# A change to a kernel

A Trainium2 kernel in Tile. Each change is traced through the code before it is run; then its result is given, and at the end why.

## The inputs

From the reference program:

~~~python
D_MODEL = 1024
BATCH = 1
SEQ = 512
DEPTH = 1
CTX_LEN = 256
GRID_W = 64
D_MIX = D_MODEL
HEAD_DIM = 64
D_POOL = D_MIX // 4
D_RWKV = (D_MIX - D_POOL) // 2
D_HGRN = D_MIX - D_POOL - D_RWKV
POOL_WINDOWS = (2, 4, 8, 16)
N_POOL_GROUPS = len(POOL_WINDOWS)
POOL_GROUP = D_POOL // N_POOL_GROUPS
H_RWKV = D_RWKV // HEAD_DIM
H_HGRN = D_HGRN // HEAD_DIM
LORA_W = 64
LORA_A = 64
N_DIR = 2
HGRN_CHUNK = 32
D_RWKV_IN = 3 * D_RWKV + N_DIR * (LORA_W + LORA_A)
D_IN = D_POOL + D_RWKV_IN + 2 * D_HGRN + N_DIR * D_HGRN + D_MIX
ALPHA = float((2 * DEPTH) ** 0.25)
BETA = float((8 * DEPTH) ** -0.25)
LN_EPS = 1e-5
GN_EPS = 64e-5
RMS_EPS = 1e-6
DEPTH_2 = 2
N_EVEN = (DEPTH_2 + 1) // 2
N_ODD = DEPTH_2 // 2
A_GROUPS = 4
A_GROUP_DIM = 128
A_WIDTH = A_GROUPS * A_GROUP_DIM
A_CHUNK = 128
B_HEADS = 4
B_HEAD_DIM = 128
B_WIDTH = B_HEADS * B_HEAD_DIM
B_CONV = 3
GDN_CHUNK = 64
AB_IN = 2 * A_WIDTH + 4 * B_WIDTH + 4 * B_HEADS
AB_MIX = A_WIDTH + B_WIDTH
C_HEADS = 8
EPS = 1e-6
def setup_inputs(seed=0):
    out = dict(first_inputs(seed))
    for name, value in second_inputs(seed + 1).items():
        if name != "x":
            out[name + "_2"] = value
    return out
def setup_inputs(seed=0):
    import zlib
    import numpy as np
    out = dict(_drawn_inputs(seed))
    spreads = {}
    factors = {'mod_b': 3.302,
     'pool_scale': 3.834,
     'rwkv_w_up': 3.036,
     'rwkv_a0': 8.0,
     'rwkv_gn_g': 6.697,
     'rwkv_gn_b': 8.0,
     'hgrn_norm_g': 6.357,
     'ada_b_2': 2.745,
     'norm1_g_2': 4.426,
     'norm2_g_2': 3.226,
     'a_ln_g_2': 8.0,
     'a_ln_b_2': 27.29,
     'b_norm_g_2': 8.0,
     'mla_q_norm_g_2': 8.0,
     'mla_kv_norm_g_2': 8.0,
     'final_g_2': 8.055}
    for name, (base, spread) in spreads.items():
        noise = np.random.default_rng([zlib.crc32(name.encode()), seed]).standard_normal(out[name].shape)
        drawn = base * np.exp(spread * noise) if base else spread * noise
        out[name] = jnp.asarray(drawn.astype(out[name].dtype))
    for name, factor in factors.items():
        out[name] = (out[name] * factor).astype(out[name].dtype)
    return out
~~~

## The kernel

This version passes the check below. Parts that the changes do not touch are left out, as marked.

~~~python
from contextlib import ExitStack, contextmanager
from itertools import chain
import numpy as np
import concourse.bass as bass
import concourse.tile as tile
from concourse import mybir
F32 = mybir.dt.float32
F32R = mybir.dt.float32r
AF = mybir.ActivationFunctionType
ALU = mybir.AluOpType
PSUM = bass.MemoryType.PSUM
DM = 1024
KB = 4
NL, NC_, NT = 512, 256, 768
ALPHA = float(2.0 ** 0.25)
CTX, LAT = (0, 256), (256, 512)
RS = 4, 3
# ... lines 18 to 22 left out
def _vec_spec():
# ... lines 24 to 28 left out
    off, out = 0, {}
# ... lines 30 to 33 left out
VEC, NVEC = _vec_spec()
# ... lines 35 to 37 left out
def _consts():
# ... lines 39 to 53 left out
    for d in range(2):
# ... lines 55 to 59 left out
        for b in (1, 2, 4, 8, 16):
            sh, th = s5 // b % 2, t5 // b % 2
# ... lines 62 to 91 left out
def _pack(c):
    off, spec, arrs = 0, {}, []
# ... lines 94 to 99 left out
CON, CONST = _consts()
# ... lines 101 to 160 left out
class B:
# ... lines 162 to 165 left out
        self.wp = ctx.enter_context(tc.tile_pool(name="wp", bufs=3))
# ... lines 167 to 170 left out
    def banks(self, **spec):
        with self.tc.tile_pool(name="ps", bufs=1, space=PSUM, reuse_waits="tile") as ps:
# ... lines 173 to 175 left out
    def stream(self, n, raw, split):
        with self.tc.tile_pool(name="st" + n, bufs=1, reuse_waits="tile") as pool:
# ... lines 178 to 188 left out
    def C(self, n, a=0, b=None):
        off, w = CON[n]
        if off >= NCON:
            off -= NCON
            return self.con1[:, off + a:off + (w if b is None else b)]
        return self.con[:, off + a:off + (w if b is None else b)]
    def cc(self, j):
        return self.C("cc", j, j + 1)
    def V(self, n, j=0, k=1):
        off, w = VEC[n]
# ... lines 199 to 201 left out
    def psum(self, tag, shape=(128, 512)):
        return self.ps.tile(list(shape), F32, tag=tag, name=tag, bufs=self.spec[tag])
    def mm(self, st="m"):
# ... lines 205 to 208 left out
        raw = pool.tile([128, KB, 128], F32, tag="raw", name="raw", bufs=nr)
        nc.sync.dma_start(raw[:, :nk], src)
        hi = pool.tile([128, KB, 128], F32R, tag="whi", name="whi", bufs=ns)
# ... lines 212 to 215 left out
    def dense(self, w, m, hh, hl, segs, nk=8, w0=0, st="m", cut=512):
# ... lines 217 to 241 left out
        for n, c0 in (("cv", 0), ("cv2", 2)):
# ... lines 243 to 247 left out
    def ada(self, s, c0, w, g, nb, out, bias, st="m"):
# ... lines 249 to 253 left out
                t = pool.tile([128, 512], F32, tag="raw", name="raw", bufs=nr)
# ... lines 255 to 257 left out
        ev = pool.tile([128, 512], F32, tag="raw", name="adaev", bufs=nr)
# ... lines 259 to 269 left out
        self.nc.scalar.activation(x, x, AF.Exp, scale=-1.0)
        self.nc.scalar.activation(x, x, AF.Ln, bias=1.0)
        self.nc.scalar.activation(x, x, AF.Exp, scale=-1.0)
    def rsqrt_bc(self, out, pieces, scale, eps):
        nc = self.nc
        for o, ps in pieces:
            nc.scalar.activation(o, ps, AF.Ln, bias=self.cc(eps), scale=scale)
        nc.scalar.activation(out, out, AF.Exp, scale=-0.5)
# ... lines 278 to 291 left out
        c0, cn = seg
# ... lines 293 to 299 left out
    def layer_norm(self, x, seg, v, tmp):
        nc = self.nc
        c0, cn = seg
        mu = self.acc_end(v, cn, tmp)
        v = self.psum("mv")
        for k in range(8):
            X = x[:, k, c0:c0 + cn]
# ... lines 307 to 321 left out
        return (self.hp.tile([128, 8, NT], F32R, tag="hh", name="hh"),
                self.hp.tile([128, 8, NT], F32R, tag="hl", name="hl"))
    def split(self, hh, hl, x):
        self.nc.scalar.copy(hh, x)
        self.nc.vector.tensor_tensor(hl, x, hh.bitcast(F32), op=ALU.subtract)
    def rms_stats(self, x, nk, segs, pool, out, scale, tag="sq"):
        nc = self.nc
        pieces = []
        for c0, cn in segs:
# ... lines 331 to 336 left out
        c0, c1 = min(c for c, _ in segs), max(c + n for c, n in segs)
# ... lines 338 to 340 left out
        C = slice(seg[0], seg[0] + seg[1])
# ... lines 342 to 347 left out
    def block1(self):
# ... lines 349 to 353 left out
        hh, hl = self.htiles()
        with tc.tile_pool(name="b1a", bufs=2) as pool, self.banks(mv=6, mi=2), self.stream("i", 12, 1):
            xr = pool.tile([128, 8, NT], F32, name="x0", bufs=1)
# ... lines 357 to 367 left out
        self.hh, self.hl = hh, hl
        with ExitStack() as ctx:
# ... lines 370 to 373 left out
            self.f1 = ctx.enter_context(tc.tile_pool(name="f1", bufs=1))
            self.f2 = ctx.enter_context(tc.tile_pool(name="f2", bufs=2))
# ... lines 376 to 413 left out
                pass
            self.late()
            for j in (4, 7):
                gated(j, self.last[j])
# ... lines 418 to 424 stand in the diff
            tmp = lambda n: pool.tile([128, 512], F32, name=n)
            for m in range(8):
                nc.gpsimd.tensor_scalar(xr[:, m, 256:], xr[:, m, 256:], ALPHA, None, op0=ALU.mult)
            def context():
                yield from self.norm_h(0, 0, CTX, self.stats(xr, CTX, tmp), hh, hl, tmp)
            def tail(seg, v):
                rstd = yield from self.layer_norm(xr, seg, v, tmp)
                c0, cn = seg
                v = self.psum("mv")
                for m in range(8):
                    x = xr[:, m, c0:c0 + cn]
                    nc.vector.scalar_tensor_tensor(x, x, self.V("ln_g", m), rstd, op0=ALU.mult, op1=ALU.mult)
                    nc.scalar.activation(x, x, AF.Identity, bias=self.V("ln_b", m))
                    self.acc_sq(v, m, x, tmp)
                    yield
                yield from self.norm_h(0, 0, seg, v, hh, hl, tmp)
            self.residual(d["w_out"], lambda m, si: mod[:, 16 + m, 0:1], hh, hl, HALVES, tail=tail, tmp=tmp,
# ... lines 442 to 447 stand in the diff
        pool, nr, _ = self.streams["m"]
        sg, e = (pool.tile([128, NL], F32, tag="raw", name=n, bufs=nr) for n in ("sg", "se"))
        nc.scalar.copy(sg, o)
        nc.vector.tensor_scalar(e, o, SIG_MIN, None, op0=ALU.max)
# ... lines 452 to 454 left out
    def pool_branch(self):
        nc = self.nc
        for j in range(2):
            o, = self.dense(self.d["w_in"], j, self.hh, self.hl, (LAT,))
            u = self.f1.tile([128, 8, 64], F32, tag="tw", name="pu")
            uf = u.rearrange("p r t -> p (r t)")
            nc.scalar.copy(uf, o)
            cs = self.f1.tile([128, 8, 64], F32, tag="G", name="pcs")
            for r in range(8):
                nc.vector.tensor_tensor_scan(cs[:, r], self.C("ones", 0, 64), u[:, r], 0.0, op0=ALU.mult, op1=ALU.add)
            tot = self.f1.tile([128, 8, 64], F32, tag="km", name="ptot")
            for g in range(2):
# ... lines 467 to 469 left out
                if right:
                    nc.gpsimd.tensor_copy(tot[P, :, 64 - right:], cs[P, :, 63:64].broadcast_to([64, 8, right]))
                nc.gpsimd.tensor_copy(tot[P, :, 0:left + 1], cs[P, :, right:right + left + 1])
                nc.vector.tensor_tensor(tot[P, :, left + 1:64 - right], cs[P, :, left + 1 + right:],
                                        cs[P, :, 0:63 - left - right], op=ALU.subtract)
# ... lines 475 to 480 left out
            pw = self.f2.tile([128, 128], F32, tag="xs", name="pw")
# ... lines 482 to 489 left out
    def conv3(self, pss, segs, out, w, off=0):
        nc = self.nc
        for (c0, cn), o in zip(segs, pss):
# ... lines 493 to 498 left out
    def shift3(self, m, segs, out, off=0):
# ... lines 500 to 530 left out
        nc.scalar.activation(kk, k, AF.Copy, scale=self.V("rwkv_k_k", p))
# ... lines 532 to 535 left out
        for c0, cn in (LAT, CTX):
# ... lines 537 to 543 left out
        for dd in range(2):
# ... lines 545 to 564 left out
        self.late = readout
    def rwkv_unit(self, p, dd, r, k, v, kk, y, pb):
        nc, tc = self.nc, self.tc
        f1 = self.f1
# ... lines 569 to 571 left out
        for nm, src, up, hb in (("w", self.xw, self.wup, "rwkv_w0"), ("a", self.xa, self.aup, "rwkv_a0")):
# ... lines 573 to 583 left out
        nc.scalar.activation(e, g, AF.Exp, scale=CDEC)
        nc.scalar.activation(g, g, AF.Exp, scale=-CDEC)
# ... lines 586 to 593 left out
        for cps in halves:
# ... lines 595 to 598 left out
            for c, n, q in runs:
                for h in range(2):
                    H = slice(64 * h, 64 * h + 64)
                    cs, Q = slice(c, c + n), slice(q, q + n)
# ... lines 603 to 633 left out
        order = ((0, 1, 2), (0, 1, 2)) if dd == 0 else ((1, 0, 2), (2, 1, 0))
        for half in range(2):
            pre = self.rwkv_pre(halves[half], dd, bk, ars[half], v)
# ... lines 637 to 644 left out
            self.late = self.rwkv_out(dd, outs, pre, ars[half], y)
    def rwkv_pre(self, cps, dd, bk, ar, v):
# ... lines 647 to 651 left out
        for i, cp in enumerate(cps):
            na = 2 if cp >= 2 else 1
            sc = self.psum("rsc", (128, 2, 2, 2, 64))
# ... lines 655 to 657 left out
            for q in range(2):
                nc.vector.tensor_tensor(scs[:, i, q, :, 0:na], sc[:, q, :, 0:na],
                                        scm[:, :, 0:na].broadcast_to([128, 2, na, 64]), op=ALU.mult)
        c32 = self.f1.tile([128, 3, 2, 32], F32, name="rc32")
        for i in range(4):
            R, q, j = slice(32 * i, 32 * i + 32), 1 - i // 2, i % 2
            eng = nc.gpsimd.tensor_copy if i == 3 else nc.scalar.copy
            eng(c32[R], scs[R, :, q, :, 0, 32 * j:32 * j + 32])
        for i, cp in enumerate(cps):
            tp = self.psum("rsc", (128, 4, 128))
            for q in range(2):
                nc.tensor.transpose(tp[:, q], bk[:, cp, 2 * q:2 * q + 2, :].rearrange("p a t -> p (a t)"), self.C("ident"))
            nc.tensor.transpose(tp[:, 2], v[:, cp * 128:cp * 128 + 128], self.C("ident"))
            nc.scalar.copy(bkt[:, i], tp[:, 0:2])
            nc.scalar.copy(uv[0:64, i, 0], tp[0:64, 2])
# ... lines 673 to 679 stand in the diff
        S, D_ = (0, 1) if dd == 0 else (1, 0)
        quads = ((64, 0), (0, 1))
        for u in range(6):
            for R, q in quads:
                rs, rd = slice(R + 32 * S, R + 32 * S + 32), slice(R + 32 * D_, R + 32 * D_ + 32)
                nc.tensor.matmul(ps[rd, 0, u], scs[rs, u // 2, q, u % 2, 0, 32 * D_:32 * D_ + 32], t[rs, u],
                                 start=True, stop=True, tile_position=(R + 32 * S, R + 32 * D_))
        for R, q in quads:
            rs, rd = slice(R + 32 * S, R + 32 * S + 32), slice(R + 32 * D_, R + 32 * D_ + 32)
            eng = nc.vector.tensor_copy if q else nc.scalar.copy
            eng(w[rd], ps[rd, 0])
            nc.scalar.copy(tt[rs, :, 32 * S:32 * S + 32], x[rs])
            nc.gpsimd.memset(tt[rd, :, 32 * S:32 * S + 32], 0.0)
            nc.scalar.copy(tt[rd, :, 32 * D_:32 * D_ + 32], x[rd])
        for u in range(6):
            for R, q in quads:
                rs, rd = slice(R + 32 * S, R + 32 * S + 32), slice(R + 32 * D_, R + 32 * D_ + 32)
                nc.tensor.matmul(ps[rs, 1, u], w[rd, u], x[rd, u],
                                 start=True, stop=True, tile_position=(R + 32 * D_, R + 32 * S))
        for R, q in quads:
            rs = slice(R + 32 * S, R + 32 * S + 32)
            if q:
                nc.vector.tensor_scalar(tt[rs, :, 32 * D_:32 * D_ + 32], ps[rs, 1], -1.0, None, op0=ALU.mult)
# ... lines 703 to 744 stand in the diff
        nc = self.nc
        scs, bkt, uv, nt = pre
        bh = slice(64, 128) if q == 0 else slice(0, 64)
        kh = slice(0, 64) if q == 0 else slice(64, 128)
        HS = (slice(0, 64), slice(64, 128))
        pe = self.f1.tile([128, 64], F32, name="pe")
        nc.gpsimd.tensor_scalar(pe, st, ecol, None, op0=ALU.mult)
        ch = self.psum("rch", (128, 4, 128))
        for h, H in enumerate(HS):
            nc.tensor.matmul(ch[bh, 0, H], scs[kh, i, q, h, 0, :], uv[kh, i, q, H], start=True, stop=False)
            nc.tensor.matmul(ch[bh, 0, H], ar[:, 2 * i + q, h, 0, :], st, start=False, stop=True)
        xs = self.f2.tile([128, 128], F32, name="xs")
        nc.scalar.copy(xs[bh], ch[bh, 0])
        for h, H in enumerate(HS):
            nc.tensor.matmul(ch[bh, 1, H], nt[bh, 2 * i + h], xs[bh, H], start=True, stop=True)
        nc.vector.tensor_scalar(uv[bh, i, q], ch[bh, 1], -1.0, None, op0=ALU.mult)
        for h, H in enumerate(HS):
            nc.tensor.matmul(ch[H, 2, 0:64], bkt[:, i, q, H], uv[:, i, q, H], start=True, stop=True)
        st2 = self.f1.tile([128, 64], F32, tag="rS", name="rS", bufs=8)
        nc.vector.scalar_tensor_tensor(st2, ch[:, 2, 0:64], ecol, pe, op0=ALU.mult, op1=ALU.add)
        return st2
    def rwkv_out(self, dd, outs, pre, ar, y):
        def emit():
            nc = self.nc
            scs, bkt, uv, nt = pre
            c0 = min(o[0] for o in outs)
            n = 64 * len(outs)
            yp = self.psum("rsc")
            for c, i, q, st in outs:
                T = slice(64 * (c - c0), 64 * (c - c0) + 64)
                for h in range(2):
                    H = slice(64 * h, 64 * h + 64)
# ... lines 777 to 798 left out
    def hgrn_pair(self, p):
        nc = self.nc
        f1, f2 = self.f1, self.f2
# ... lines 802 to 806 left out
        for (c0, cn), o in zip((LAT, CTX), self.dense(self.d["w_in"], 16 + p, self.hh, self.hl, (LAT, CTX), st="f")):
            nc.scalar.copy(ft[:, c0:c0 + cn], o[:, :cn])
        for c0, n in ((2, 4), (0, 2)):
# ... lines 810 to 813 left out
        oa = f1.tile([128, NL], F32, name="hoa")
        for dd in range(2):
# ... lines 816 to 852 left out
    def hgrn_unit(self, p, dd, q, it, z, oa):
        nc = self.nc
        f1, f2 = self.f1, self.f2
# ... lines 856 to 859 left out
        nc.scalar.activation(gf, gf, AF.Exp, scale=-1.0)
        nc.scalar.activation(gf, gf, AF.Ln, scale=rom, bias=rom)
# ... lines 862 to 877 left out
        order = (0, 1, 2, 3, 4, 5) if dd == 0 else (1, 0, 5, 4, 3, 2)
        for n, c in enumerate(order):
            if c >= 2:
# ... lines 881 to 885 left out
                J = 128 * (j - j0)
                for h in range(2):
                    H = slice(64 * h, 64 * h + 64)
                    sc = self.psum("mf")
                    for l in range(6):
                        for i in range(4):
                            T = slice(J + 32 * i, J + 32 * i + 32)
# ... lines 893 to 906 left out
                    for i in range(4):
                        R = slice(32 * i, 32 * i + 32)
                        nc.gpsimd.tensor_copy(sct[R, h, R], rd[R])
                    for i in (0, 64):
                        sb, tb = (i, i + 32) if dd == 0 else (i + 32, i)
                        nc.scalar.copy(sct[sb:sb + 32, h, tb:tb + 32], sc[sb:sb + 32, 192:224])
                    sb, tb = (0, 64) if dd == 0 else (64, 0)
                    nc.scalar.copy(sct[sb:sb + 64, h, tb:tb + 64], sc[sb:sb + 64, 224:288])
# ... lines 915 to 917 left out
                op = self.psum("mf")
                nc.tensor.matmul(op[:, :128], s, qe, start=True, stop=False)
                for h in range(2):
                    H = slice(64 * h, 64 * h + 64)
                    nc.tensor.matmul(op[H, :128], it[:, c, H], sct[:, h], start=False, stop=True)
                O = oa[:, 128 * j:128 * j + 128]
                if dd == 0:
                    nc.scalar.copy(O, op[:, :128])
                else:
                    nc.vector.tensor_tensor(O, op[:, :128], O, op=ALU.add)
            if n < 5:
                tp = self.psum("mf", (128, 4, 128))
                nc.tensor.transpose(tp[:, 0], kd[:, c], self.C("ident"))
                kt = f2.tile([128, 128], F32, name="hkt")
                nc.scalar.copy(kt, tp[:, 0])
                nc.tensor.matmul(tp[:, 1], kt, it[:, c], start=True, stop=True)
                s2 = f2.tile([128, 128], F32, name="hS")
                nc.gpsimd.memset(s2, 0.0)
                for h in range(2):
                    H = slice(64 * h, 64 * h + 64)
                    nc.vector.scalar_tensor_tensor(s2[H, H], s[H, H], ge[H, c:c + 1], tp[H, 1, H], op0=ALU.mult, op1=ALU.add)
# ... lines 939 to 947 stand in the diff
                self.residual(d["ab_w_out"], self.gcol(0, 2), hh, hl, groups, tmp=tmp,
                              tail=lambda seg, v: self.norm_h(0, 1, seg, v, hh, hl, tmp))
            self.tap("x2", xr)
            self.ffn(0, hh, hl, both, groups, lambda tmp: lambda seg, v: self.norm_h(1, 0, seg, v, hh, hl, tmp))
            self.tap("x3", xr)
        hh, hl = self.mla(hh, hl)
        with self.banks(mm=6, mv=2):
            with tc.tile_pool(name="nh", bufs=2, reuse_waits="tile") as pool, self.stream("r", *RS):
# ... lines 956 to 958 left out
            self.tap("x4", xr)
            self.ffn(1, hh, hl, (LAT,), HALVES, lambda tmp: lambda seg, v: self.final(seg, v, tmp))
    def gcol(self, l, gate):
        return lambda m, si: self.m2[l][:, 8 * gate + m, si:si + 1]
    def final(self, seg, v, tmp):
        nc, xr = self.nc, self.xr
        c0, cn = seg
        rstd = tmp("rstd")[:, :cn]
        self.rsqrt_bc(rstd, [(rstd, self.acc_end(v, cn, tmp))], 1.0 / (32 * DM), 1)
        yield
        for m in range(8):
            x = xr[:, m, c0:c0 + cn]
            nc.vector.scalar_tensor_tensor(x, x, self.V("final_g_2", m), rstd, op0=ALU.mult, op1=ALU.mult)
            nc.sync.dma_start(self.d["out"][:, m, c0 - 256:c0 - 256 + cn], x)
            yield
# ... lines 974 to 977 left out
        a = self.xp.tile([128, 8], F32, tag="na", name="na", bufs=3)
# ... lines 979 to 985 left out
    def residual(self, w, gcol, hh, hl, groups, nk=8, w0=0, tail=None, tmp=None, square=True, fill=None, per=1):
        nc = self.nc
        fill = fill or iter(())
        for segs in groups:
            v = self.psum("mv") if tail else None
            for m in range(8):
# ... lines 992 to 995 left out
                for j in ((m - 1,) if 0 < m < 7 else (6, 7) if m else ()):
                    if tail:
                        X = self.xr[:, j, segs[0][0]:sum(segs[0])]
# ... lines 999 to 1005 left out
    def ffn(self, l, hh, hl, segs, groups, tail):
        nc, tc, d = self.nc, self.tc, self.d
        with tc.tile_pool(name="ff", bufs=1, reuse_waits="tile") as fp, tc.tile_pool(name="ft", bufs=2, reuse_waits="tile") as tp, \
                self.stream("r", *RS):
            at = {"sq": "fc0", "ht": "fc1", "ce": "ce", "rstd": "rstd"}
# ... lines 1011 to 1033 left out
    def D(self, spec, tile_, n, a=0, b=None):
        off, w = spec[n]
        return tile_[:, off + a:off + (w if b is None else b)]
    def ab_mixer(self, hh, hl):
        nc, tc, d = self.nc, self.tc, self.d
        both = (LAT, CTX)
        W = d["ab_w_in"]
        with ExitStack() as ctx:
# ... lines 1042 to 1044 left out
            f1 = self.f1 = ctx.enter_context(tc.tile_pool(name="g1", bufs=1, reuse_waits="tile"))
            f2 = self.f2 = ctx.enter_context(tc.tile_pool(name="g2", bufs=2, reuse_waits="tile"))
# ... lines 1047 to 1058 left out
            for (c0, cn), o in zip(both, pss):
                C = slice(c0, c0 + cn)
                nc.scalar.activation(la[0:64, C], o[0:64, :cn], AF.Abs, bias=dtb)
                nc.vector.tensor_scalar(t[0:64, C], o[0:64, :cn], dtb, 0.0, op0=ALU.add, op1=ALU.max)
                nc.vector.tensor_scalar(AB[64:128, C], o[64:128, :cn], SIG_MIN, None, op0=ALU.max)
            self.sigmoid(AB[64:128])
            nc.scalar.activation(la[0:64], la[0:64], AF.Exp, scale=-1.0)
            nc.scalar.activation(la[0:64], la[0:64], AF.Ln, bias=1.0)
            nc.vector.tensor_tensor(la[0:64], la[0:64], t[0:64], op=ALU.add)
            nc.vector.tensor_scalar(la[0:64], la[0:64], nea[0:64], None, op0=ALU.mult)
            for dd in range(2):
                R = slice(32 * dd, 32 * dd + 32)
                sl = slice(None) if dd == 0 else slice(None, None, -1)
                for c in range(0, NT, 128):
                    nc.vector.tensor_tensor_scan(AB[R, c:c + 128][:, sl], self.C("ones")[R], la[R, c:c + 128][:, sl], 0.0,
                                                 op0=ALU.mult, op1=ALU.add)
            tm = f1.tile([128, 6, 128], F32, name="abT")
            for c0 in (0, 4):
                n = min(4, 6 - c0)
                tp = self.psum("rsc", (128, 4, 128))
                for j in range(n):
                    nc.tensor.transpose(tp[:, j], AB[:, (c0 + j) * 128:(c0 + j + 1) * 128], self.C("ident"))
                nc.scalar.copy(tm[:, c0:c0 + n], tp[:, :n])
            self.AB, self.tm = AB, tm
            self.late = None
            gd = chain.from_iterable(self.gdn_head(h, W, hh, hl) for h in range(4))
            gm = self.gmlp(W, hh, hl)
            for _ in gd:
                pass
            self.late()
            for _ in gm:
# ... lines 1090 to 1096 stand in the diff
                    b = self.gsg if j == 7 else f2.tile([128, NT], F32, tag=("gvT", "gkT")[j % 2], name="mb")
                    if j < 7:
                        nc.sync.dma_start(b, self.ygate[:, j])
                    nc.gpsimd.tensor_tensor(a, a, b, op=ALU.mult)
                if "mixg" in self.taps:
                    nc.sync.dma_start(d["tap_mixg"][:, j], a)
                for c0, cn in both:
# ... lines 1104 to 1106 left out
    def gmlp(self, W, hh, hl):
        nc, d = self.nc, self.d
        f1, f2 = self.f1, self.f2
        both = (LAT, CTX)
# ... lines 1111 to 1115 left out
        for g in range(4):
            pss = self.dense(W, 4 + g, hh, hl, both, st="f")
            a = f1.tile([128, NT], F32, name="av")
            for (c0, cn), o in zip(both, pss):
                nc.scalar.copy(a[:, c0:c0 + cn], o[:, :cn])
            for c0 in (0, 4):
                n = min(4, 6 - c0)
                tp = self.psum("mf", (128, 4, 128))
# ... lines 1124 to 1141 left out
        for g in range(4):
            T = slice(128 * g, 128 * g + 128)
# ... lines 1144 to 1176 left out
    def gdn_head(self, h, W, hh, hl):
        nc = self.nc
        f1, f2 = self.f1, self.f2
        both = (LAT, CTX)
        kq = f2.tile([128, 6, 2, 128], F32, name="kq")
        rn = f1.tile([128, 2, 6, 128], F32, name="grn")
        pieces = []
        for i, nm in ((1, "gk"), (0, "gq"), (2, "gv")):
            t = f1.tile([128, 6, 128], F32, tag="gt", name=nm, bufs=2)
            tf = t.rearrange("p c t -> p (c t)")
            pss = self.dense(W, 8 + 4 * i + h, hh, hl, both)
            self.conv3(pss, both, tf, [self.V("b_conv_w_2", 12 * j + 4 * i + h) for j in range(3)])
# ... lines 1189 to 1191 left out
            dst = kq[:, :, 1 - i] if i < 2 else t
            nc.vector.tensor_tensor(dst, th, t, op=ALU.mult)
            if i < 2:
                nc.gpsimd.tensor_tensor(rn[:, i], dst, dst, op=ALU.mult)
                rf = rn[:, i].rearrange("p c t -> p (c t)")
                for c0, cn in both:
# ... lines 1198 to 1201 left out
        for i in (1, 0):
            nc.vector.scalar_tensor_tensor(kq[:, :, 1 - i], kq[:, :, 1 - i], 1.0 if i else 128.0 ** -0.5, rn[:, i],
                                           op0=ALU.mult, op1=ALU.mult)
        out = []
        for nm, src in (("gvT", t), ("gkT", kq[:, :, 0])):
            tt = f2.tile([128, 6, 128], F32, name=nm)
            for c0 in (0, 4):
                n = min(4, 6 - c0)
                tp = self.psum("rsc", (128, 4, 128))
                for j in range(n):
                    nc.tensor.transpose(tp[:, j], src[:, c0 + j], self.C("ident"))
                nc.scalar.copy(tt[:, c0:c0 + n], tp[:, :n])
# ... lines 1214 to 1222 stand in the diff
            rn = f1.tile([128, NT], F32, tag="gt", name="gon", bufs=2)
            nc.gpsimd.tensor_tensor(rn, oa, oa, op=ALU.mult)
            pieces = []
            for c0, cn in both:
                o = self.psum("rsc")
                nc.tensor.matmul(o[:, :cn], self.C("ones"), rn[:, c0:c0 + cn], start=True, stop=True)
                pieces.append((rn[:, c0:c0 + cn], o[:, :cn]))
            self.rsqrt_bc(rn, pieces, 1.0 / 128, 1)
            nc.vector.scalar_tensor_tensor(oa, oa, self.V("b_norm_g_2"), rn, op0=ALU.mult, op1=ALU.mult)
            self.goa = oa
# ... lines 1233 to 1239 stand in the diff
        AB, tm = self.AB, self.tm
        end = 127 if dd == 0 else 0
        gc = tm[:, :, 32 * dd + h]
        bc = tm[:, :, 64 + 32 * dd + h]
# ... lines 1244 to 1252 stand in the diff
            o = self.mm()[:, :cn].rearrange("p (c t) -> p c t", t=128)
            nc.tensor.matmul(o.rearrange("p c t -> p (c t)"), sel[R], AB[R, c0:c0 + cn], start=True, stop=True,
                             tile_position=(32 * dd, 0))
            nc.vector.tensor_tensor(E[:, C], o, gc[:, C].rearrange("p (c o) -> p c o", o=1).broadcast_to([128, n, 128]),
                                    op=ALU.subtract)
            nc.scalar.activation(qg[:, C], o, AF.Exp)
            nc.vector.tensor_tensor(cols[:, 1, C], o[:, :, end], gc[:, C], op=ALU.subtract)
            nc.scalar.copy(cols[:, 2, C], o[:, :, end])
        nc.scalar.activation(cols[:, 1:3], cols[:, 1:3], AF.Exp)
        nc.scalar.activation(cols[:, 0], gc, AF.Exp)
        nc.vector.scalar_tensor_tensor(cols[:, 0], cols[:, 0], -1.0, bc, op0=ALU.mult, op1=ALU.mult)
        mn = self.C2(f"mneg{dd}").rearrange("p (o t) -> p o t", o=1).broadcast_to([128, 6, 128])
# ... lines 1265 to 1321 stand in the diff
            nc.scalar.copy(X[Q[i], :, Q[i]], x[Q[i]])
        HS, HD = slice(64 * S, 64 * S + 64), slice(64 * D_, 64 * D_ + 64)
        nc.gpsimd.memset(tn[HS], 0.0)
        for i in range(2):
            nc.scalar.copy(tn[Q[2 * S + i], :, 32 * i:32 * i + 32], t[Q[2 * S + i]])
        ps = self.psum("rsc", (128, 2, 6, 32))
        prs = [(2 * r + S, 2 * r + D_) for r in range(2)]
        for c in range(6):
            for s, e in prs:
                nc.tensor.matmul(ps[Q[e], 0, c], aT[Q[s], c, Q[e]], t[Q[s], c], start=True, stop=True,
                                 tile_position=(32 * s, 32 * e))
        for n, (s, e) in enumerate(prs):
            (nc.vector.tensor_copy if n else nc.scalar.copy)(w[Q[e]], ps[Q[e], 0])
        s0, e0 = prs[S]
        for c in range(6):
            for s, e in prs:
                nc.tensor.matmul(ps[Q[s], 1, c], w[Q[e], c], x[Q[e], c], start=True, stop=True,
                                 tile_position=(32 * e, 32 * s))
            nc.tensor.matmul(ps[Q[e0], 1, c], x[Q[e0], c], w[Q[e0], c], start=True, stop=True,
                             tile_position=(32 * e0, 32 * e0))
        nc.scalar.activation(tn[Q[e0], :, 32 * S:32 * S + 32], ps[Q[e0], 1], AF.Copy, scale=-1.0)
        for n, (s, e) in enumerate(prs):
            nc.vector.tensor_scalar(X[Q[s], :, Q[e]], ps[Q[s], 1], -1.0, None, op0=ALU.mult)
        pw = self.psum("rsc", (128, 6, 64))
        for c in range(6):
# ... lines 1347 to 1376 stand in the diff
        with ExitStack() as ctx:
            ctx.enter_context(self.banks(mm=2, ms=2, mt=2))
            f1 = self.f1 = ctx.enter_context(tc.tile_pool(name="m1", bufs=1, reuse_waits="tile"))
            f2 = self.f2 = ctx.enter_context(tc.tile_pool(name="m2p", bufs=2, reuse_waits="tile"))
            con3 = f1.tile([128, CONST3.shape[1]], F32, name="con3")
            nc.sync.dma_start(con3, d["const3"])
            self.C3 = lambda n: self.D(CON3, con3, n)
# ... lines 1384 to 1390 left out
            for m in (3, 4, 5, 0, 1, 2):
                segs = both if m > 2 else (LAT,)
                pss = self.dense(d["mla_w_in"], m, hh, hl, segs)
                for (c0, cn), o in zip(segs, pss):
                    dst = zq[:, m] if m < 3 else zk[:, m - 3, c0:c0 + cn] if m < 5 else kr[:, c0:c0 + cn]
                    nc.scalar.copy(dst, o[:, :cn])
            for z, nk, segs, g, zz in ((zk, 2, both, "mla_kv_norm_g_2", self.ck),
# ... lines 1398 to 1400 left out
                n = z.shape[2]
# ... lines 1402 to 1427 left out
    def mla_values(self, n):
        nc, f1, f2 = self.nc, self.f1, self.f2
# ... lines 1430 to 1433 left out
        for c in range(0, 6, 2):
            o = self.mm().rearrange("p (c n) -> p c n", c=2)
            for e in range(2):
                T = slice(128 * (c + e), 128 * (c + e) + 128)
# ... lines 1438 to 1445 left out
    def mla_rope_q(self, n):
        nc, f2 = self.nc, self.f2
# ... lines 1448 to 1453 left out
        for j in range(2):
            H, O = slice(64 * j, 64 * j + 64), slice(64 - 64 * j, 128 - 64 * j)
# ... lines 1456 to 1459 left out
    def mla_qk(self, h):
        nc, f2 = self.nc, self.f2
        both = (LAT, CTX)
# ... lines 1463 to 1466 left out
        for (c0, cn), o in zip(both, self.dense(self.d["mla_w_uk"], h, *self.ck, both, 2)):
            self.split(*(z[:, c0:c0 + cn] for z in k), o[:, :cn])
        return q, k
    def mla_attend(self, h, q, k, qr, val, hh, hl):
        nc, f2 = self.nc, self.f2
        both = (LAT, CTX)
        scale = 192.0 ** -0.5
        H = slice(64 * (h % 2), 64 * (h % 2) + 64)
        (qh, ql), (kh, kl), (krh, krs), (vh, vl) = q, k, self.kr, val
        for half in range(2):
            pth, ptl = (f2.tile([128, 6, 256], F32R, name=n) for n in ("pth", "ptl"))
            for t in range(2):
                T = slice(128 * (2 * half + t), 128 * (2 * half + t) + 128)
                P = slice(128 * t, 128 * t + 128)
                o = self.psum("ms", (128, 1024))
                for c0, cn, at in ((256, 512, 0), (0, 256, 512)):
# ... lines 1483 to 1485 left out
                    for j, (a, b) in enumerate(mms):
                        nc.tensor.matmul(o[:, at:at + cn], a, b, start=(j == 0), stop=(j == 4))
                mx = f2.tile([128, 2], F32, name="mx")
                nc.vector.reduce_max(mx[:, 0:1], o[:, :NT], axis=mybir.AxisListType.X)
                nc.vector.tensor_scalar(mx[:, 1:2], mx[:, 0:1], -scale, None, op0=ALU.mult)
                p = f2.tile([128, NT], F32, name="p")
                sm = f2.tile([128, 2], F32, name="sm")
                nc.scalar.activation(p, o[:, :NT], AF.Exp, bias=mx[:, 1:2], scale=scale, accum_out=sm[:, 0:1])
# ... lines 1494 to 1496 left out
                for c0 in (0, 4):
                    n = min(4, 6 - c0)
                    tp = self.psum("mt", (128, 4, 128))
# ... lines 1500 to 1508 left out
            T = slice(256 + 256 * half, 512 + 256 * half)
            self.split(hh[:, h, T], hl[:, h, T], o[:, :256])
def build(tc, d, taps=()):
    with ExitStack() as ctx:
        b = B(ctx, tc, d, taps)
# ... lines 1514 to 1519 stand in the diff
    nc = bacc.Bacc("TRN2", target_bir_lowering=False, num_devices=1)
    arrays = prepare(inputs)
    d = {n: nc.dram_tensor(n, a.shape, mybir.dt.from_np(a.dtype), kind="ExternalInput").ap() for n, a in arrays.items()}
    d["out"] = nc.dram_tensor("out", (128, 8, NL), F32, kind="ExternalOutput").ap()
# ... lines 1524 to 1528 left out
~~~

## The check

Each version is built for the chip and then run in the instruction-level simulator with its race detector on. The run must end, and the outputs must be finite and agree with the reference within bounds. A version can fail by a data race, a semaphore race, a deadlock, NaN or inf, wrong values, a read of memory that it has not written, or a refusal by the build. The simulator fills memory that was never written with NaN and refuses most reads of bytes that still belong to an earlier tile. Tile gives a tile its slot at its first write; tiles of one tag take their slots in the order in which the code first writes them, while other ready work may be reordered; a deadlock over slots is found when the kernel is built.

## Change 1, to the kernel above

~~~diff
--- before.py
+++ after.py
@@ -418,7 +418,8 @@
         self.xp = self.ctx.enter_context(tc.tile_pool(name="xp", bufs=1, reuse_waits="tile"))
         self.vec2 = self.xp.tile([128, NVEC - NV1], F32, name="vec2")
         nc.sync.dma_start(self.vec2, d["vec"][:, NV1:])
-        xr = self.xr = self.xp.tile([128, 8, NT], F32, name="xr")
+        self.xctx = ExitStack()
+        xr = self.open_x()
         nc.sync.dma_start(xr[:, :, 256:], d["x0"][:, :, 256:])
         nc.sync.dma_start(xr[:, :, 0:256], d["x2"])
         with tc.tile_pool(name="b1c", bufs=2, reuse_waits="tile") as pool, self.banks(mm=5, mv=3), self.stream("r", *RS):
@@ -442,6 +443,9 @@
                           square=False, fill=context(), per=4)
         self.hh, self.hl = hh, hl
         self.tap("x1", xr[:, :, 256:])
+    def open_x(self):
+        self.xr = self.xctx.enter_context(self.tc.tile_pool(name="xr", bufs=1, reuse_waits="tile")).tile([128, 8, NT], F32, name="xr")
+        return self.xr
     def gate(self, j):
         nc = self.nc
         o, = self.dense(self.d["w_in"], 25 + j, self.hh, self.hl, (LAT,))
@@ -673,7 +677,7 @@
             nc.scalar.copy(uv[64:128, i, 1], tp[64:128, 2])
         if self.late:
             self.late()
-        x, t = self.inv32(c32.rearrange("p i h t -> p (i h) t"), 6, dd, self.f1, "r", "rch")
+        x, t = self.inv32(c32.rearrange("p i h t -> p (i h) t"), [(slice(0, 6), dd)], self.f1, "r", "rch")
         tt = self.f2.tile([128, 6, 64], F32, name="rtt")
         w = self.f1.tile([128, 6, 32], F32, tag="rc32", name="rw32")
         ps = self.psum("rch", (128, 2, 6, 32))
@@ -703,42 +707,50 @@
             else:
                 nc.scalar.activation(tt[rs, :, 32 * D_:32 * D_ + 32], ps[rs, 1], AF.Copy, scale=-1.0)
         return scs, bkt, uv, tt
-    def inv32(self, c32, U, dd, pool, pre, bank):
-        nc = self.nc
-        def bc(n, w):
-            return self.C(n).rearrange("p (o t) -> p o t", o=1).broadcast_to([128, U, w])
+    def inv32(self, c32, groups, pool, pre, bank):
+        nc = self.nc
+        U = c32.shape[1]
         def tl(n, w, tag=None):
             return pool.tile([128, U, w], F32, tag=pre + (tag or n), name=pre + n)
         m0, m1 = self.C("m16", 0, 1), self.C("m16", 1, 2)
         off = tl("off", 32)
-        nc.gpsimd.tensor_tensor(off, c32, bc(f"off{dd}", 32), op=ALU.mult)
         a, x16, sh, pr = tl("a16", 16), tl("x16", 16), tl("sh", 16), tl("pr", 16)
-        nc.gpsimd.tensor_copy(x16, bc("i16", 16))
-        nc.vector.tensor_scalar(a, c32[:, :, 0:16], m0, None, op0=ALU.mult)
-        nc.vector.scalar_tensor_tensor(a, c32[:, :, 16:32], m1, a, op0=ALU.mult, op1=ALU.add)
-        for j in (range(15, 0, -1) if dd == 0 else range(15)):
-            W = slice(j, 16) if dd == 0 else slice(0, j + 1)
-            n = W.stop - W.start
-            nc.vector.stream_shuffle(sh[:, :, W], x16[:, :, W], [j] * 16 + [16 + j] * 16)
-            nc.vector.tensor_tensor(pr[:, :, W], sh[:, :, W], a[:, :, j:j + 1].broadcast_to([128, U, n]), op=ALU.mult)
+        for g, dd in groups:
+            n = g.stop - g.start
+            def bc(nm, w):
+                return self.C(nm).rearrange("p (o t) -> p o t", o=1).broadcast_to([128, n, w])
+            def rev(x):
+                return x if dd == 0 else x[:, :, ::-1]
+            nc.gpsimd.tensor_tensor(off[:, g], c32[:, g], bc(f"off{dd}", 32), op=ALU.mult)
+            nc.gpsimd.tensor_copy(x16[:, g], rev(bc("i16", 16)))
+            nc.vector.tensor_scalar(a[:, g], rev(c32[:, g, 0:16]), m0, None, op0=ALU.mult)
+            nc.vector.scalar_tensor_tensor(a[:, g], rev(c32[:, g, 16:32]), m1, a[:, g], op0=ALU.mult, op1=ALU.add)
+        for j in range(15, 0, -1):
+            W = slice(j, 16)
+            for g, dd in groups:
+                i = j if dd == 0 else 15 - j
+                nc.vector.stream_shuffle(sh[:, g, W], x16[:, g, W], [i] * 16 + [16 + i] * 16)
+            nc.vector.tensor_tensor(pr[:, :, W], sh[:, :, W], a[:, :, j:j + 1].broadcast_to([128, U, 16 - j]), op=ALU.mult)
             nc.vector.tensor_tensor(x16[:, :, W], x16[:, :, W], pr[:, :, W], op=ALU.subtract)
         x = tl("x32", 32)
-        nc.vector.tensor_scalar(x[:, :, 0:16], x16, m0, None, op0=ALU.mult)
-        nc.vector.tensor_scalar(x[:, :, 16:32], x16, m1, None, op0=ALU.mult)
+        for g, dd in groups:
+            X = x16[:, g] if dd == 0 else x16[:, g, ::-1]
+            nc.scalar.activation(x[:, g, 0:16], X, AF.Copy, scale=m0)
+            nc.vector.tensor_scalar(x[:, g, 16:32], X, m1, None, op0=ALU.mult)
         t, w = tl("t32", 32), tl("w16", 32, "c32")
         def flat(z):
             return z.rearrange("p u t -> p (u t)")
         nc.vector.transpose(flat(t), flat(x))
-        ps = self.psum(bank, (128, 2, U, 32))
+        ps = self.psum(bank, (128, U, 32))
         for n in range(2):
             for u in range(U):
                 for i in range(4):
                     R = slice(32 * i, 32 * i + 32)
                     l, r = (off, t) if n == 0 else (w, x)
-                    nc.tensor.matmul(ps[R, n, u], l[R, u], r[R, u], start=True, stop=True, tile_position=(32 * i, 32 * i))
+                    nc.tensor.matmul(ps[R, u], l[R, u], r[R, u], start=True, stop=True, tile_position=(32 * i, 32 * i))
             if n == 0:
-                nc.scalar.copy(w, ps[:, 0])
-        nc.vector.tensor_tensor(x, x, ps[:, 1], op=ALU.subtract)
+                nc.scalar.copy(w, ps)
+        nc.vector.tensor_tensor(x, x, ps, op=ALU.subtract)
         nc.vector.transpose(flat(t), flat(x))
         return x, t
     def rwkv_chunk(self, i, q, ecol, pre, ar, st):
@@ -939,9 +951,17 @@
                 s = s2
     def block2(self):
         nc, tc, d = self.nc, self.tc, self.d
-        xr, both = self.xr, (LAT, CTX)
+        both = LAT, CTX
         groups = (LAT,), (CTX,)
-        hh, hl = self.ab_mixer(self.hh, self.hl)
+        with tc.tile_pool(name="scr3", bufs=1, space=bass.MemoryType.DRAM) as pool:
+            xs = pool.tile([128, 8, NT], F32, name="xs")
+            for k in range(8):
+                nc.sync.dma_start(xs[:, k], self.xr[:, k])
+            self.xctx.close()
+            hh, hl = self.ab_mixer(self.hh, self.hl)
+            xr = self.open_x()
+            for k in range(8):
+                nc.sync.dma_start(xr[:, k], xs[:, k])
         with self.banks(mm=6, mv=2):
             with tc.tile_pool(name="nh", bufs=2, reuse_waits="tile") as pool, self.stream("r", *RS):
                 tmp = lambda n: pool.tile([128, 512], F32, name=n)
@@ -1090,7 +1110,7 @@
                 pass
             hh, hl = self.htiles()
             for j in range(8):
-                a = self.goa if j == 7 else f2.tile([128, NT], F32, tag=("gE", "gqg")[j % 2], name="ma")
+                a = self.goa if j == 7 else f2.tile([128, NT], F32, tag=("gE", "gqg")[j % 2], name="ma", bufs=3)
                 if j < 7:
                     nc.sync.dma_start(a, self.ymix[:, j])
                 if j >= 4:
@@ -1214,9 +1234,8 @@
             out.append(tt)
         vT, kT = out
         oa = f1.tile([128, NT], F32, name="goa")
-        for dd in range(2):
-            self.gdn_dir(h, dd, kq, kT, vT, oa)
-            yield
+        self.gdn_dirs(h, kq, kT, vT, oa)
+        yield
         last = self.late
         def finish():
             last()
@@ -1233,7 +1252,7 @@
             if h < 3:
                 nc.sync.dma_start(self.ymix[:, 4 + h], oa)
         self.late = finish
-    def gdn_dir(self, h, dd, kq, kT, vT, oa):
+    def gdn_decay(self, h, dd, kq, kb):
         nc = self.nc
         f1, f2 = self.f1, self.f2
         both = (LAT, CTX)
@@ -1244,9 +1263,9 @@
         R = slice(32 * dd, 32 * dd + 32)
         RB = slice(64 + 32 * dd, 96 + 32 * dd)
         sel = self.C2("sel", 128 * h, 128 * h + 128)
-        E = f2.tile([128, 6, 128], F32, name="gE")
-        qg = f2.tile([128, 6, 128], F32, name="gqg")
-        cols = f2.tile([128, 3, 6], F32, name="gcols")
+        E = f2.tile([128, 6, 128], F32, name="gE", bufs=3)
+        qg = f2.tile([128, 6, 128], F32, name="gqg", bufs=3)
+        cols = f2.tile([128, 3, 6], F32, name="gcols", bufs=4)
         for c0, cn in both:
             C = slice(c0 // 128, (c0 + cn) // 128)
             n = cn // 128
@@ -1265,57 +1284,71 @@
         nc.gpsimd.tensor_tensor(E, E, mn, op=ALU.add)
         nc.scalar.activation(E, E, AF.Exp)
         nc.gpsimd.tensor_tensor(qg, qg, kq[:, :, 1], op=ALU.mult)
-        kb = f1.tile([128, 6, 128], F32, name="gkb")
         for c0, cn in both:
             C = slice(c0 // 128, (c0 + cn) // 128)
             o = self.mm()[:, :cn].rearrange("p (c t) -> p c t", t=128)
             nc.tensor.matmul(o.rearrange("p c t -> p (c t)"), sel[RB], AB[RB, c0:c0 + cn], start=True, stop=True,
                              tile_position=(64 + 32 * dd, 0))
             nc.vector.tensor_tensor(kb[:, C], o, E[:, C], op=ALU.mult)
-        at, aT = E, kb
+        return E, qg, cols, bc
+    def gdn_dirs(self, h, kq, kT, vT, oa):
+        nc = self.nc
+        f1, f2 = self.f1, self.f2
+        kb = f1.tile([128, 2, 6, 128], F32, name="gkb")
+        E, qg, cols, bc = zip(*(self.gdn_decay(h, dd, kq, kb[:, dd]) for dd in range(2)))
         for c in range(0, 6, 2):
             o = self.psum("rsc", (128, 2, 2, 128))
             for j in range(2):
                 nc.tensor.matmul(o[:, j], kq[:, c + j, 0], kq[:, c + j], start=True, stop=True)
-            nc.vector.tensor_tensor(aT[:, c:c + 2], o[:, :, 0], kb[:, c:c + 2], op=ALU.mult)
-            nc.vector.tensor_tensor(at[:, c:c + 2], o[:, :, 1], E[:, c:c + 2], op=ALU.mult)
-        nt = self.gdn_inv(aT, dd)
+            for dd in range(2):
+                nc.vector.tensor_tensor(kb[:, dd, c:c + 2], o[:, :, 0], kb[:, dd, c:c + 2], op=ALU.mult)
+                nc.vector.tensor_tensor(E[dd][:, c:c + 2], o[:, :, 1], E[dd][:, c:c + 2], op=ALU.mult)
         if self.late:
             self.late()
-        order = (0, 1, 2, 3, 4, 5) if dd == 0 else (1, 0, 5, 4, 3, 2)
-        S = f1.tile([128, 128], F32, name="gS", bufs=8)
+        nt = self.gdn_inv(kb)
+        order = (0, 1, 2, 3, 4, 5), (1, 0, 5, 4, 3, 2)
+        S = f1.tile([128, 2, 128], F32, name="gS", bufs=8)
         nc.gpsimd.memset(S, 0.0)
-        vn = f1.tile([128, 6, 128], F32, name="gvn")
+        vn = f1.tile([128, 2, 6, 128], F32, name="gvn")
         Ss = {}
-        for n, c in enumerate(order):
-            Ss[c] = S
-            S = self.gdn_chunk(c, n, nt, kq, kT, vT, bc, cols, S, vn)
+        for n in range(6):
+            cs = [o[n] for o in order]
+            for dd, c in enumerate(cs):
+                Ss[dd, c] = S[:, dd]
+            S = self.gdn_chunks(cs, n, nt, kq, kT, vT, bc, cols, S, vn)
         def emit():
-            for c0, n in ((0, 2), (2, 4)):
-                yp = self.psum("rsc")
-                for c in range(c0, c0 + n):
-                    T = slice(128 * (c - c0), 128 * (c - c0) + 128)
-                    nc.tensor.matmul(yp[:, T], Ss[c], qg[:, c], start=True, stop=False)
-                    nc.tensor.matmul(yp[:, T], vn[:, c], at[:, c], start=False, stop=True)
-                O = oa[:, 128 * c0:128 * (c0 + n)]
-                if dd == 0:
-                    nc.scalar.copy(O, yp[:, :128 * n])
-                else:
-                    nc.vector.tensor_tensor(O, yp[:, :128 * n], O, op=ALU.add)
+            for dd in range(2):
+                for c0, n in ((0, 2), (2, 4)):
+                    yp = self.psum("rsc")
+                    for c in range(c0, c0 + n):
+                        T = slice(128 * (c - c0), 128 * (c - c0) + 128)
+                        nc.tensor.matmul(yp[:, T], Ss[dd, c], qg[dd][:, c], start=True, stop=False)
+                        nc.tensor.matmul(yp[:, T], vn[:, dd, c], E[dd][:, c], start=False, stop=True)
+                    O = oa[:, 128 * c0:128 * (c0 + n)]
+                    if dd == 0:
+                        nc.scalar.copy(O, yp[:, :128 * n])
+                    else:
+                        nc.vector.tensor_tensor(O, yp[:, :128 * n], O, op=ALU.add)
         self.late = emit
-    def gdn_inv(self, aT, dd):
+    def gdn_inv(self, aT):
         nc = self.nc
         f1 = self.f1
         Q = [slice(32 * i, 32 * i + 32) for i in range(4)]
-        c32 = f1.tile([128, 6, 32], F32, name="gc32")
-        m = self.C2(f"gst{dd}").rearrange("p (o t) -> p o t", o=1).broadcast_to([128, 6, 32])
-        for i in range(4):
-            eng = nc.gpsimd if i % 2 else nc.vector
-            eng.tensor_tensor(c32[Q[i]], aT[Q[i], :, Q[i]], m[Q[i]], op=ALU.mult)
-        x, t = self.inv32(c32, 6, dd, f1, "g", "rsc")
+        c32 = f1.tile([128, 12, 32], F32, name="gc32")
+        for dd in range(2):
+            m = self.C2(f"gst{dd}").rearrange("p (o t) -> p o t", o=1).broadcast_to([128, 6, 32])
+            for i in range(4):
+                eng = nc.gpsimd if i % 2 else nc.vector
+                eng.tensor_tensor(c32[Q[i], 6 * dd:6 * dd + 6], aT[Q[i], dd, :, Q[i]], m[Q[i]], op=ALU.mult)
+        x12, t12 = self.inv32(c32, [(slice(0, 6), 0), (slice(6, 12), 1)], f1, "g", "rsc")
+        tn12 = f1.tile([128, 12, 64], F32, name="gtn")
+        w12 = f1.tile([128, 12, 32], F32, tag="gc32", name="gw32")
+        return [self.gdn_inv128(aT[:, dd], *(z[:, 6 * dd:6 * dd + 6] for z in (x12, t12, tn12, w12)), dd) for dd in range(2)]
+    def gdn_inv128(self, aT, x, t, tn, w, dd):
+        nc = self.nc
+        f1 = self.f1
+        Q = [slice(32 * i, 32 * i + 32) for i in range(4)]
         X = self.f2.tile([128, 6, 128], F32, name="gX")
-        tn = f1.tile([128, 6, 64], F32, name="gtn")
-        w = f1.tile([128, 6, 32], F32, tag="gc32", name="gw32")
         S, D_ = (0, 1) if dd == 0 else (1, 0)
         nc.gpsimd.memset(X, 0.0)
         for i in range(4):
@@ -1347,30 +1380,35 @@
             nc.tensor.matmul(pw[HD, c], aT[HS, c, HD], tn[HS, c], start=True, stop=True)
         w2 = f1.tile([128, 6, 64], F32, name="gw64")
         nc.scalar.copy(w2[HD], pw[HD])
-        pz = self.psum("rch", (128, 6, 64))
+        pz = self.psum("rsc", (128, 6, 64))
         for c in range(6):
             nc.tensor.matmul(pz[HS, c], w2[HD, c], X[HD, c, HD], start=True, stop=True)
         nc.vector.tensor_scalar(X[HS, :, HD], pz[HS], -1.0, None, op0=ALU.mult)
         return X
-    def gdn_chunk(self, c, n, nt, kq, kT, vT, bc, cols, S, vn):
+    def gdn_chunks(self, cs, n, nt, kq, kT, vT, bc, cols, S, vn):
         nc = self.nc
         f2 = self.f2
-        bv = f2.tile([128, 128], F32, name="gbv")
-        nc.gpsimd.tensor_scalar(bv, vT[:, c], bc[:, c:c + 1], None, op0=ALU.mult)
-        ch = self.psum("rch", (128, 4, 128))
-        nc.tensor.matmul(ch[:, 0], kq[:, c, 0], S, start=True, stop=True)
-        x = f2.tile([128, 128], F32, name="gx", bufs=1)
-        nc.vector.scalar_tensor_tensor(x, ch[:, 0], cols[:, 0, c:c + 1], bv, op0=ALU.mult, op1=ALU.add)
-        nc.tensor.matmul(ch[:, 1], nt[:, c], x, start=True, stop=True)
-        v2 = f2.tile([128, 128], F32, name="gv2", bufs=1)
-        nc.vector.tensor_scalar(v2, ch[:, 1], cols[:, 1, c:c + 1], None, op0=ALU.mult)
-        nc.scalar.copy(vn[:, c], ch[:, 1])
-        if n < 5:
-            nc.tensor.matmul(ch[:, 2], kT[:, c], v2, start=True, stop=True)
-            S2 = self.f1.tile([128, 128], F32, name="gS", bufs=8)
-            nc.vector.scalar_tensor_tensor(S2, S, cols[:, 2, c:c + 1], ch[:, 2], op0=ALU.mult, op1=ALU.add)
-            S = S2
-        return S
+        bv = f2.tile([128, 2, 128], F32, name="gbv")
+        x = f2.tile([128, 2, 128], F32, name="gx", bufs=1)
+        v2 = f2.tile([128, 2, 128], F32, name="gv2", bufs=1)
+        ch = self.psum("rch", (128, 2, 2, 128))
+        D = list(enumerate(cs))
+        for dd, c in D:
+            nc.gpsimd.tensor_scalar(bv[:, dd], vT[:, c], bc[dd][:, c:c + 1], None, op0=ALU.mult)
+        for dd, c in D:
+            nc.tensor.matmul(ch[:, dd, 0], kq[:, c, 0], S[:, dd], start=True, stop=True)
+            nc.vector.scalar_tensor_tensor(x[:, dd], ch[:, dd, 0], cols[dd][:, 0, c:c + 1], bv[:, dd], op0=ALU.mult, op1=ALU.add)
+        for dd, c in D:
+            nc.tensor.matmul(ch[:, dd, 1], nt[dd][:, c], x[:, dd], start=True, stop=True)
+            nc.vector.tensor_scalar(v2[:, dd], ch[:, dd, 1], cols[dd][:, 1, c:c + 1], None, op0=ALU.mult)
+            nc.scalar.copy(vn[:, dd, c], ch[:, dd, 1])
+        if n == 5:
+            return None
+        S2 = self.f1.tile([128, 2, 128], F32, name="gS", bufs=8)
+        for dd, c in D:
+            nc.tensor.matmul(ch[:, dd, 0], kT[:, c], v2[:, dd], start=True, stop=True)
+            nc.vector.scalar_tensor_tensor(S2[:, dd], S[:, dd], cols[dd][:, 2, c:c + 1], ch[:, dd, 0], op0=ALU.mult, op1=ALU.add)
+        return S2
     def mla(self, hh, hl):
         nc, tc, d = self.nc, self.tc, self.d
         both = (LAT, CTX)
@@ -1514,6 +1552,7 @@
         b.block1()
         if "only1" not in taps:
             b.block2()
+        b.xctx.close()
 def kernel(**inputs):
     import concourse.bacc as bacc
     from concourse.bass_utils import run_bass_kernel_spmd
~~~

### Trace

1. The hunks in order.
- `block1`: `xr` moves from pool `xp` to its own pool, entered on `self.xctx` by `open_x`.
- `inv32`: takes `groups` of (slice, direction), runs direction 1 on reversed columns, and uses one PSUM region `(128, U, 32)` twice.
- `rwkv_pre`: call adapted, one group of six.
- `block2`: `xr` is copied to a DRAM tile `xs`, its pool is closed, `ab_mixer` runs, then `xr` is reopened and reloaded.
- `ab_mixer`: `ma` tiles get `bufs=3` on tags `gE` and `gqg`.
- `gdn_head`: one `gdn_dirs` instead of two `gdn_dir`.
- `gdn_decay`: `gE` and `gqg` with 3 slots, `gcols` with 4.
- `gdn_dirs`: `gkb`, `gvn`, `gS` doubled, scores shared between directions, `self.late()` called before the inverse, and one `emit` for both directions.
- `gdn_inv`, `gdn_inv128`: 12 units in `inv32`; `pz` moves from `rch` to `rsc`.
- `gdn_chunks`: both directions in one `rch` tile `(128, 2, 2, 128)`.
- `build`: closes `xctx`.

2. Does the spill of `xr` keep its data? Both halves are loaded in `block1` (`xr[:, :, 256:]` and `xr[:, :, 0:256]`). The eight stores `xs[:, k]` cover k = 0, 3, 7 and all 768 columns. The reload `xr[:, k]` from `xs[:, k]` covers the same. Two DMAs on one queue are not ordered by issue, as the Trainium skill states in DMA: Bandwidth & Descriptors, but `xs` is a tile, so the read after write gets a completion wait. After `open_x`, the local `xr` and `self.xr` name the new tile. `b.xctx.close()` stands after `block2`, inside the outer stack. With `only1` it closes the first pool. Nothing fails here.

3. Is the reversed elimination the same arithmetic? For direction 1, `a'[t] = a[15-t]` and `x16'[t] = i16[15-t]`. At j = 15, i = 0 and `W` = column 15, the original column 0; the old loop had j = 0 and `W` = 0..0. At j = 8, i = 7, new columns 8..15 are old 7..0. At j = 1, i = 14, old 14..0. The coefficient `a[:, :, j]` is old column 15-j = i. The shuffle list names partition i, and partitions were not reversed. The final `x16[:, g, ::-1]` restores the columns. For direction 0 the loop is the old one. The values agree.

4. Is the shared `ps` in `inv32` safe? Its size is 12*32*4 = 1536 bytes, below a 2 KiB bank. In pass 0, u = 0, 6, 11, each matmul is a whole group with `start=True, stop=True`. `nc.scalar.copy(w, ps)` reads it; pass 1 takes `w` as its operand, so it follows the copy. The flags clear bits, not data, over the bank and quadrant (Trainium skill, PSUM — Partial Sum Buffer), and no group is left open. `w` reuses tag `gc32` after `off` and `a` have read `c32`; `gw32` then follows `w16`. This closes.

5. Are the new operands legal? `nc.scalar.activation(x[:, g, 0:16], X, AF.Copy, scale=m0)` is an SBUF read with a per-partition scale. The gpsimd operations touch `off`, `x16`, `bv`, `c32` and `S`, among others, all SBUF; PSUM reads stay on vector and scalar. Yes, legal.

6. Does `gdn_chunks` overwrite anything early? `ch[:, dd, 0]` is written, read into `x`, and written again by the `kT` matmul, which needs `v2`, hence `ch[:, dd, 1]`, hence `x`. `ch` is 512 floats, one bank. `S` takes 1 + 5 = 6 tiles per head out of 8; the previous head's `emit` stands before the next memset. At n = 5 `None` is returned and not used. Values hold.

7. Now the slots of `gE`. Question: how many must live at once? Head 0 writes E(0,0) to slot 0 and E(0,1) to slot 1; `self.late` is None. Its new `emit`, wrapped in `finish`, is left pending, and it reads `E[dd][:, c]` and `qg[dd][:, c]` for both directions. Head 1 runs `gdn_decay` for dd = 0 (slot 2) and dd = 1, whose first write `nc.vector.tensor_tensor(E[:, C], o, ...)` needs a fourth slot with `bufs=3`. So E(1,1) must wait for E(0,0). The last readers of E(0,0) are `nc.tensor.matmul(yp[:, T], vn[:, dd, c], E[dd][:, c], ...)`, created by `self.late()` further down in head 1. `qg` is in the same position; `gcols` has 4 and is not.

8. Can reordering rescue that? The emit matmuls do not depend on E(1,1) through data; they need `yp = self.psum("rsc")`. Directly before those in code order stand three `rsc` tiles of head 1, `o` for c = 0, 2, 4. Each is `(128, 2, 2, 128)` = 2048 bytes, a full bank. Each `o` is released only after four products, including `kb[:, 1, ...]` and `E[1][:, c:c + 2]`, and both need E(1,1). Tiles of one tag are first written in code order, so `yp` comes after these three. With three or fewer `rsc` slots the chain is: E(1,1) waits for E(0,0), E(0,0) for `yp`, `yp` for an `o` release, and that release for E(1,1).

9. How many `rsc` slots are there? The `banks` line of `ab_mixer` is left out. The visible tags are `mm`, `mf`, `rsc`, `rch`, over 8 banks. `dense` over `(LAT, CTX)` gives one result per segment, of 512 and 256 columns, for both the default and `st="f"`; kept as `pss`, they suggest two banks each for `mm` and `mf`. `rch` takes at least one. That leaves at most 3 for `rsc`. Four would escape, as one `yp` could then be recycled through the dd = 0 part, but four does not fit under that reading. Whether `dense` holds both at once is on unseen lines.

10. Does the old order show the difference? There `late` lagged by one direction and two slots sufficed: E(k) needed E(k-2), whose emit stood within direction k-1. Now the lag is a whole head.

11. The rest. The `ma` tiles come after the last `self.late()`. `pz` takes `rsc` after `pw` was copied to `w2`, so one slot would do. `gkb` of head 1 follows the inverse of head 0. `gvn` of head 1 follows `late`. SBUF growth nearly equals the 24 KiB freed from `xr`; the total cannot be formed.

12. Weighing: the arithmetic and the spill hold. The fault is the slot cycle over `gE`/`gqg` and `rsc` at head 1, present on every schedule if `rsc` has at most 3 banks. The build should find it. The forecast is a deadlock; the doubt lies in the unseen bank count.

Verdict before the run: it deadlocks (chance of passing: 25 in 100).

### Result

The version deadlocked.

~~~text
DeadlockException: Deadlock detected!
Tile na_21258 (needed by I-21259, InstTensorScalarPtr from kernel.py::999) is waiting for a slot of tag 'na' (without tag= or offset=, a tile's tag is its name) of pool 'xp' (bufs=3); all of that tag's slots are held by na_16055, na_16386, na_20822.
Tile gx16_13328 (needed by I-13332, InstTensorCopy from kernel.py::725) is waiting for a slot of tag 'gx16' (without tag= or offset=, a tile's tag is its name) of pool 'g1' (bufs=1); all of that tag's slots are held by gx16_12504.
Tile gtn_13507 (needed by I-13515, InstMemset from kernel.py::1357) is waiting for a slot of tag 'gtn' (without tag= or offset=, a tile's tag is its name) of pool 'g1' (bufs=1); all of that tag's slots are held by gtn_12683.
Tile whi_13019 (needed by I-13021, InstTensorCopy from kernel.py::213) is waiting for a slot of tag 'whi' (without tag= or offset=, a tile's tag is its name) of pool 'wp' (bufs=2); all of that tag's slots are held by whi_12940, whi_12970.
Tile raw_13096 (needed by I-13097, InstDMACopy from kernel.py::210) is waiting for a slot of tag 'raw' (without tag= or offset=, a tile's tag is its name) of pool 'wp' (bufs=2); all of that tag's slots are held by raw_13017, raw_13047.
Tile gE_12402 (needed by I-12407, InstTensorTensor from kernel.py::1275) is waiting for a slot of tag 'gE' (without tag= or offset=, a tile's tag is its name) of pool 'g2' (bufs=3); all of that tag's slots are held by gE_11594, gE_11621, gE_12375.
Tile mm_12426 (needed by I-12427, InstMatmult from kernel.py::1290) is waiting for a slot of tag 'mm' (without tag= or offset=, a tile's tag is its name) of pool 'ps' (bufs=3); all of that tag's slots are held by mm_12405, mm_12411, mm_12423.
Tile rsc_12443 (needed by I-12444, InstMatmult from kernel.py::1302) is waiting for a slot of tag 'rsc' (without tag= or offset=, a tile's tag is its name) of pool 'ps' (bufs=2); all of that tag's slots are held by rsc_12429, rsc_12436.
[cut]
~~~

## Trying a fix

Steps 7 and 8 found this: gE_12402 is head 1's direction 1, shut out of three gE slots by gE_11594 and gE_11621 of head 0 and gE_12375 of head 1. rsc_12429 and rsc_12436 hold both rsc slots, so the readout cannot start. It must precede the second decay; a fourth slot costs space.

~~~diff
--- before.py
+++ after.py
@@ -1296,4 +1296,6 @@
         f1, f2 = self.f1, self.f2
         kb = f1.tile([128, 2, 6, 128], F32, name="gkb")
+        if self.late:
+            self.late()
         E, qg, cols, bc = zip(*(self.gdn_decay(h, dd, kq, kb[:, dd]) for dd in range(2)))
         for c in range(0, 6, 2):
@@ -1304,6 +1306,4 @@
                 nc.vector.tensor_tensor(kb[:, dd, c:c + 2], o[:, :, 0], kb[:, dd, c:c + 2], op=ALU.mult)
                 nc.vector.tensor_tensor(E[dd][:, c:c + 2], o[:, :, 1], E[dd][:, c:c + 2], op=ALU.mult)
-        if self.late:
-            self.late()
         nt = self.gdn_inv(kb)
         order = (0, 1, 2, 3, 4, 5), (1, 0, 5, 4, 3, 2)
~~~

Head 0's readout now takes its rsc tiles before head 1's scores and so can release its gE and gqg tiles without waiting for the second decay, so three slots suffice. The readout needs nothing from the new head, and its gt, gvn and gS uses keep their order. No SBUF is added. The main doubt is what the deadlock hid: the printed growth of 24720 bytes slightly exceeds the 24576 freed. Chance of passing: 82 in 100.

The patched version passed the check.

The run confirms that the earlier readout clears the deadlock and that the build fits; the patched version was not run on a chip. The patch cures the fault and keeps the merged directions. It gives up the later place of the readout: head 1's score tiles now queue for `rsc` behind it. "It must precede the second decay" holds, with three slots, for the order in which the work runs, of the readout's dd = 0 part. In the code the printed lines only ask that the readout take its `rsc` tiles before head 1's scores take theirs. A call between the decays and the scores, and a fourth slot for `gE` and `gqg`, were not tried.

## Why change 1 failed

The deciding rule is the check's: tiles of one tag are first written in code order, so a deferred reader that takes an `rsc` tile cannot pass earlier `rsc` tiles, whatever its data allow. Before the change the readout lagged by one direction. It was called within the very next direction, after that direction's scores, so two `gE` and two `gqg` slots held every live tile, and the score tiles before it needed no slot that it had to release.

On a chip. The build stops while the instructions are being ordered, so no program exists and nothing reaches a chip.

The trace in hindsight. The trace's forecast of a deadlock was right, by the true cause. Steps 7 and 8 decided it.

Step 9 is false in one guess, that the segments "suggest two banks each for `mm` and `mf`": the message prints `mm` with bufs=3. Its conclusion, at most three `rsc` banks, holds; the count is two, and the message settles that doubt.

Step 11's growth recounts to 24,720 bytes per partition, before padding, against 24,576 for `xr`, so "nearly equals" stands. The patched version adds no tile and passed, so the total fits.

To carry over. When two passes are merged and a deferred reader now lags by both, count the tiles of each tag alive at the next pass's first writes, and, where a write needs a slot more than there are, check that the deferred call can run without that write: it must not queue, for want of slots, behind earlier tiles of a tag it shares whose release depends on that write.
